# A change to a kernel

A Trainium2 kernel in raw Bass. Each change is traced through the code before it is run; then its result is given, and at the end why.

## The inputs

From the reference program:

~~~python
D_MODEL = 2048
BATCH = 1
SEQ = 256
DEPTH = 2
HEAD_DIM = 128
N_HEADS = D_MODEL // HEAD_DIM
BLOCK = 128
GRID_W = 64
ROW_WIN = 8
COL_WIN = 16
A_HEADS = N_HEADS // 2
B_HEADS = N_HEADS // 2
DIFF_QK_DIM = HEAD_DIM // 2
LAMBDA_INIT = 0.2
C_HEADS = N_HEADS // 2
C_PATTERNS = ((128, 1), (512, 4), (2048, 16))
C_GROUPS = len(C_PATTERNS)
D_HEADS = N_HEADS // 2
D_KV_HEADS = D_HEADS // 4
D_HALF_WINDOW = 128
ROPE_THETA = 500000.0
ROPE_FRACTION = 4
RMS_EPS = 1e-6
NEG_INF = -1e30
EVEN_IN_WIDTHS = (
    A_HEADS * HEAD_DIM, A_HEADS * HEAD_DIM, A_HEADS * HEAD_DIM, A_HEADS * HEAD_DIM,
    B_HEADS * 2 * DIFF_QK_DIM, B_HEADS * 2 * DIFF_QK_DIM, B_HEADS * HEAD_DIM, B_HEADS * HEAD_DIM,
)
EVEN_OUT = A_HEADS * HEAD_DIM + B_HEADS * HEAD_DIM
ODD_OUT = C_HEADS * HEAD_DIM + D_HEADS * HEAD_DIM
kernel_name = "hybrid_natten_diff_dilated_swa_encoder"
_drawn_inputs = setup_inputs
def setup_inputs(seed: int = 0) -> dict:
    key = jax.random.key(seed)
    ks = jax.random.split(key, 16)
    d = D_MODEL
    def nrm(k, shape, scale):
        return jax.random.normal(k, shape, jnp.float32) * scale
    even_in = sum(EVEN_IN_WIDTHS)
    odd_in = sum(ODD_IN_WIDTHS)
    return {
        "x": nrm(ks[0], (BATCH, SEQ, D_MODEL), 1.0),
        "l0_pre_g": 1.0 + nrm(ks[1], (d,), 0.05),
        "l0_w_in": nrm(ks[2], (d, even_in), d ** -0.5),
        "l0_rpb": nrm(ks[3], (A_HEADS, 2 * ROW_WIN - 1, 2 * COL_WIN - 1), 0.5),
        "l0_lam_q1": nrm(ks[4], (DIFF_QK_DIM,), 0.1),
        "l0_lam_k1": nrm(ks[5], (DIFF_QK_DIM,), 0.1),
        "l0_lam_q2": nrm(ks[6], (DIFF_QK_DIM,), 0.1),
        "l0_lam_k2": nrm(ks[7], (DIFF_QK_DIM,), 0.1),
        "l0_subln_g": 1.0 + nrm(ks[8], (HEAD_DIM,), 0.05),
        "l0_w_out": nrm(ks[9], (EVEN_OUT, d), EVEN_OUT ** -0.5),
        "l0_post_g": 1.0 + nrm(ks[10], (d,), 0.05),
        "l1_pre_g": 1.0 + nrm(ks[11], (d,), 0.05),
        "l1_w_in": nrm(ks[12], (d, odd_in), d ** -0.5),
        "l1_sink": nrm(ks[13], (D_HEADS,), 1.0),
        "l1_w_out": nrm(ks[14], (ODD_OUT, d), ODD_OUT ** -0.5),
        "l1_post_g": 1.0 + nrm(ks[15], (d,), 0.05),
    }
def setup_inputs(seed=0):
    import zlib
    import numpy as np
    out = dict(_drawn_inputs(seed))
    spreads = {}
    factors = {'l1_sink': 8.0}
    for name, (base, spread) in spreads.items():
        noise = np.random.default_rng([zlib.crc32(name.encode()), seed]).standard_normal(out[name].shape)
        drawn = base * np.exp(spread * noise) if base else spread * noise
        out[name] = jnp.asarray(drawn.astype(out[name].dtype))
    for name, factor in factors.items():
        out[name] = (out[name] * factor).astype(out[name].dtype)
    return out
~~~

## The kernel

This version passes the check below. Parts that the changes do not touch are left out, as marked.

~~~python
from contextlib import ExitStack
import numpy as np
import concourse.bass as bass
from concourse import mybir
ALU = mybir.AluOpType
ACT = mybir.ActivationFunctionType
AX_X = mybir.AxisListType.X
F32 = mybir.dt.float32
F32R = mybir.dt.float32r
P = 128
SEQ = 256
D_MODEL = 2048
NT = SEQ // P
KT = D_MODEL // P
NB = 512
CK = 4
CHUNKS = KT // CK
HEAD = 128
UH = NB // HEAD
BODY = 3 * CHUNKS
RAW = 4
SPLIT = 3
NEG = -1.0e30
EPS = 1e-6
OUT_BLOCKS = D_MODEL // NB
GRID_W = 64
ROWS = SEQ // GRID_W
RPB_R, RPB_C = 15, 31
SCALE = HEAD ** -0.5
SCALE_B = (HEAD // 2) ** -0.5
LAMBDA_INIT = 0.2
CREDIT = 1
CREDITED = ("o_full", "o_taken", "pt_full", "pt_ready", "probs_ready", "unit_done", "o_squared", "roped")
BODIES = (5, 8)
LAYER_CHUNKS = [n * BODY + CHUNKS + OUT_BLOCKS * CHUNKS for n in BODIES]
CHUNK0 = (0, LAYER_CHUNKS[0])
ALL_CHUNKS = sum(LAYER_CHUNKS)
OUT_ORDER = ([(0, c) for c in range(3)] + [(1, c) for c in range(3)] + [(0, 3), (1, 3)]
             + [(2, c) for c in range(4)] + [(3, c) for c in range(4)])
OUT_SET = (1, 2, 0, 1)
START = ((0, 0), (1, 0), (0, 1), (1, 1), (2, 0), (2, 1), (3, 0), (3, 1))
GATE_SLOTS = (0, 1, 3, 5)
TURN_SLOTS = (2, 4, 5, 7)
OUT_SLOTS = tuple(CHUNKS + OUT_ORDER.index((n, 3)) + 1 for n in range(OUT_BLOCKS - 1))
LAST = CHUNKS + len(OUT_ORDER) - 1
RS_WAITS = {(0, 0): 1, (0, 2): 2, (1, 0): 3}
HEADS = (16, 48)
UNITS = (4, 11)
PROJ0 = (0, 3 * BODIES[0] + 1)
PARTS = ((0, 0), (0, 1), (1, 0))
CONST_COLS = {}
# ... lines 52 to 56 left out
CONST_N = _at
class Unit:
    def __init__(self, kind, layer, body, index, step=0, mask=None):
        self.kind, self.layer, self.mask = kind, layer, mask
        self.step = step
        self.body = body + step
        self.index = index + step
        self.heads = 8 if kind == "D" else UH
    def head(self, j):
        return CREDIT + UH * self.index + j
    def plain(self, j):
        return UH * self.index + j - (2 * UH if self.layer else 0)
    def diff(self, j):
        return UH * self.index + j - 2 * UH
    def at(self, j):
        return 5 + 2 * j if self.kind == "D" else 5 + 4 * j
    def fills(self, h):
        if self.kind == "D":
            return {2: (0, 1), 3: (2, 3), 4: (4,)}.get(h, ())
        return {2: (0, 1), 4: (2, 3)}.get(h, ())
    def stages(self, h, *offsets):
        return [j for j in range(self.heads) if h - self.at(j) in offsets]
ATTENTION = [
# ... lines 80 to 83 left out
def build(nc, weights, x_turned, x_nat, x_perm, consts, identity, pre_g, post_g, rpb, lam, subln, sink, out):
    with ExitStack() as ctx:
        def sb(name, shape, dt=F32):
            return ctx.enter_context(nc.sbuf_tensor(name, shape, dt))
        def sem(name):
            return ctx.enter_context(nc.semaphore(name))
        credit = sb("credit", [P, len(CREDITED)])
        raw = sb("raw", [P, RAW, CK * NB])
# ... lines 92 to 94 left out
        act_lo = sb("act_lo", [P, KT, SEQ], F32R)
        unit = sb("unit", [P, 3, NT, NB])
        mix = sb("mix", [P, NT, D_MODEL])
        resid = sb("resid", [P, NT, D_MODEL])
        qT = [sb(f"qT_{part}", [P, UH * SEQ], F32R) for part in ("hi", "lo")]
        kT = [sb(f"kT_{part}", [P, UH * SEQ], F32R) for part in ("hi", "lo")]
        scores = sb("scores", [P, 2, NT * SEQ])
        probs = sb("probs", [P, 2, NT * SEQ])
        late_k = sb("late_k", [P, SEQ])
        pT = sb("pT", [P, 2 * SEQ])
        unit_out = sb("unit_out", [P, NT, NB])
        ident = sb("ident", [P, P])
        cst = sb("cst", [P, CONST_N])
        postg = sb("postg", [P, D_MODEL])
        preg = sb("preg", [P, 2, KT])
        rope_c = sb("rope_c", [P, 256])
        rope_s = sb("rope_s", [P, 256])
# ... lines 112 to 149 left out
        scores_flat = scores[:, :, :].rearrange("p a n -> p (a n)")
        probs_flat = probs[:, :, :].rearrange("p a n -> p (a n)")
        unit_out_flat = unit_out[:, :, :].rearrange("p t n -> p (t n)")
        acc = [[ctx.enter_context(nc.psum_tensor(f"acc{s}_{t}", [P, NB], F32)) for t in range(NT)]
               for s in range(3)]
        bank = [ctx.enter_context(nc.psum_tensor(f"bank_{n}", [P, NB], F32)) for n in ("x", "y")]
        X, Y = bank
        names = ("ident_in consts_in preg_in vecs_in resid_in postg_in out_sent "
                 "nat_in first_in first_hi first_lo hi_ready lo_ready chunk_used tile_done proj_ready roped rope_a "
                 "turn_full turn_hi turn_taken qk_full qk_hi qk_ready "
                 "s_full masked maxed negm_ready probs_ready sink_ready "
                 "map0_full map1_full map0_max map1_max map0_neg map1_neg map0_exp map1_exp b_inv b_w b_scaled "
                 "pt_full pt_ready o_full o_squared o_taken unit_done "
                 "m_new m_diff m_exp m_wsum m_scaled "
                 "pre_sq pre_sum pre_var pre_std pre_rdy lam_p lam_s lam_e bias_rdy "
                 "y_sq y_scaled y_sum y_var y_std y_rdy "
                 "rs_v rs_s rs_rdy tanh_done gate_u gate_done").split()
        S = {n: sem(n) for n in names}
        x_in = [sem(f"x_in{h}") for h in range(2 * CHUNKS)]
        x_new = [sem(f"x_new{t}") for t in range(NT)]
        landed = [sem(f"landed{i}") for i in range(RAW)]
        bias_in_two = [sem(f"bias_in_two{i}") for i in range(UH)]
        def const(name):
            a, n = CONST_COLS[name]
            return cst[:, a:a + n]
        def loops(eng, layer):
            yield None, 0, 0
            for kind, lay, body, index, count, mask in ATTENTION:
                if lay != layer:
                    continue
                if count == 1:
                    yield Unit(kind, lay, body, index, 0, mask), body, 0
                else:
                    with eng.Fori(0, count) as i:
                        yield Unit(kind, lay, body, index, i, mask), body, i
        def qk_parts(u, f):
            if u.kind == "D" and f in (2, 3):
                return None
            if u.kind == "D" and f == 4:
                return kT[0][:, 0:SEQ], kT[1][:, 0:SEQ], SEQ
            return *(v[:, f % 2 * NB:(f % 2 + 1) * NB] for v in (qT, kT)[f // 2]), NB
        block = ctx.enter_context(nc.Block())
        @block.sync
        def _(sp):
            def load_x(h):
                sp.dma_start(xT[:, 2 * h:2 * h + 2, :], x_turned[:, 2 * h:2 * h + 2, :]).then_inc(x_in[h], 16)
            for half in range(2):
                load_x(half)
                cols = slice(half * CK * NB // 2, (half + 1) * CK * NB // 2)
                sp.dma_start(raw[:, 0, cols], weights[0][:, cols]).then_inc((S["first_in"], landed[0])[half], 16)
            for c in range(1, RAW):
                sp.dma_start(raw[:, c, :], weights[c]).then_inc(landed[c], 16)
                load_x(2 * c)
                load_x(2 * c + 1)
            with sp.Fori(1, ALL_CHUNKS // RAW) as n:
                src = [sp.snap(n * RAW + r) for r in range(RAW)]
                free = [sp.snap(n * RAW + r - RAW + 1) for r in range(RAW)]
                for r in range(RAW):
                    sp.wait_ge(S["lo_ready"], free[r])
                    sp.dma_start(raw[:, r, :], weights[bass.ds(src[r], 1)].rearrange("a p n -> p (a n)")).then_inc(
                        landed[r], 16)
            for t in range(NT):
                for n in range(OUT_BLOCKS):
                    cols = slice(n * NB, (n + 1) * NB)
                    sp.wait_ge(x_new[t], OUT_BLOCKS + n + 1)
                    sp.dma_start(out[t * P:(t + 1) * P, cols], resid[:, t, cols]).then_inc(S["out_sent"], 16)
            sp.wait_ge(S["out_sent"], 16 * NT * OUT_BLOCKS)
        @block.gpsimd
        def _(pool):
            for n, name in enumerate(CREDITED):
                pool.memset(credit[:, n:n + 1], 0.0).then_inc(S[name], CREDIT)
            pool.wait_ge(x_in[-1], 16)
            pool.dma_start(cst[:, :], consts).then_inc(S["consts_in"], 16)
            pool.dma_start(lamv[:, :, :].rearrange("p a b -> p (a b)"), lam.partition_broadcast(P)).then_inc(
                S["vecs_in"], 16)
            pool.dma_start(subg[:, :], subln.partition_broadcast(P)).then_inc(S["vecs_in"], 16)
            pool.dma_start(sinkb[:, :], sink.partition_broadcast(P)).then_inc(S["vecs_in"], 16)
            for h in range(8):
                for t in range(NT):
                    for half in range(2):
                        r = 2 * t + half
                        src = bass.AP(rpb.tensor, h * RPB_R * RPB_C + (7 - r) * RPB_C + 15 - (GRID_W - 1),
                                      [[1, GRID_W], [RPB_C, ROWS], [1, GRID_W]])
                        at = (h * NT + t) * SEQ
                        pool.dma_start(bias_in[half * 64:half * 64 + 64, at:at + SEQ].rearrange(
                            "p (j k) -> p j k", j=ROWS), src).then_inc(bias_in_two[h // 2], 16)
            pool.wait_ge(S["pre_sq"], NT)
            pool.dma_start(postg[:, :], post_g[0].partition_broadcast(P)).then_inc(S["postg_in"], 16)
            def rotate(u, k, blk, cols, group):
                width = group // 4
                groups = cols // group
                shape = [P, NT, groups, width]
                v = unit[:, blk, :, 0:cols].rearrange("p t (g c) -> p t g c", c=group)
                cos, sin = (const(f"{name}{u.layer}").rearrange("p (t c) -> p t c", t=NT).unsqueeze(2)
                            for name in ("cos", "sin"))
                rc, rs = (a[:, 0:NT * groups * width].rearrange("p (t g c) -> p t g c", t=NT, c=width)
                          for a in (rope_c, rope_s))
                h = width // 2
                idx = (slice(None),) * 3
                first, second, whole = idx + (slice(0, h),), idx + (slice(h, width),), idx + (slice(0, width),)
                count = 2 * (u.index - 2) + k
                pool.tensor_tensor(rc, v[whole], cos.to_broadcast(shape), ALU.mult).then_inc(S["rope_a"], 1)
                pool.tensor_tensor(rs[first], v[second], sin[first].to_broadcast(shape[:3] + [h]),
                                   ALU.mult).then_inc(S["rope_a"], 1)
                pool.tensor_tensor(rs[second], v[first], sin[second].to_broadcast(shape[:3] + [h]),
                                   ALU.mult).then_inc(S["rope_a"], 1)
                pool.wait_ge(S["rope_a"], 3 * count + 3)
                pool.tensor_tensor(v[whole], rc, rs, ALU.add).then_inc(S["roped"], 1)
            pool.wait_ge(S["consts_in"], 16)
            for layer in range(2):
                for u, _, _ in loops(pool, layer):
                    if u is None or u.kind == "A":
                        continue
                    turns = ((0, NB), (1, NB), (2, 2 * HEAD)) if u.kind == "D" else ((0, NB), (1, NB))
                    for k, (blk, cols) in enumerate(turns):
                        pool.wait_ge(S["proj_ready"], PROJ0[layer] + 3 * u.body - 2 + k)
                        pool.wait_ge(S["roped"], CREDIT + 2 * (u.index - 2) + k)
                        rotate(u, k, blk, cols, HEAD // 2 if layer == 0 else HEAD)
                if layer == 0:
                    pool.wait_ge(S["masked"], 2 * UH)
                    for t in range(NT):
                        pool.dma_start(resid[:, t, :], x_perm[t * P:(t + 1) * P, :]).then_inc(S["resid_in"], 16)
            pool.wait_ge(x_new[1], OUT_BLOCKS)
            pool.dma_start(postg[:, :], post_g[1].partition_broadcast(P)).then_inc(S["postg_in"], 16)
        @block.tensor
        def _(pe):
            def products(g, buf, places, tiles, first, done=None, lower=None):
                if places[0] == (0, 0):
                    pe.wait_ge(S["lo_ready"], g + 1)
                terms = [(kk, t, act_hi, w) for kk, t in places for w in (w_hi, w_lo)]
                terms += [(kk, t, act_lo, w_hi) for kk, t in places]
                for n, (kk, t, a, w) in enumerate(terms):
                    if lower is not None and n == 2 * len(places):
                        pe.wait_ge(S["turn_taken"], lower)
                    kt = first + kk
                    m = nc.tensor.matmul(tiles[t][:, :], a[:, kt, t * P:(t + 1) * P], w[:, buf, kk * NB:(kk + 1) * NB],
# ... lines 286 to 289 left out
            def half_chunk(g, buf, half, tiles, first, lower=None):
                products(g, buf, [(kk, t) for kk in (2 * half, 2 * half + 1) for t in range(NT)], tiles, first,
                         S["chunk_used"] if half == 1 else None, lower)
            def tile_chunk(g, buf, t, tiles, first, lower=None, first_done=None):
                products(g, buf, [(kk, t) for kk in range(CK)], tiles, first,
                         S["chunk_used"] if t == 1 else first_done, lower)
# ... lines 296 to 307 left out
            def turn(f, srcs):
                if f >= 2:
                    pe.wait_ge(S["turn_taken"], f - 1)
                for n, src in enumerate(srcs):
                    m = nc.tensor.transpose(bank[f % 2][:, n * P:(n + 1) * P], src, ident[:, :])
                m.then_inc(S["turn_full"], 1)
            def turn_x(k):
                c, t = START[k]
                pe.wait_ge(x_new[t], c + 1)
                turn(16 + k, [resid[:, t, kt * P:(kt + 1) * P] for kt in range(c * CK, (c + 1) * CK)])
            def turn_mix(layer, c, f):
                if f == 0:
                    pe.wait_ge(S["gate_done"], 4 * layer + c + 1)
                k = 2 * c + f
                turn(16 * layer + 8 + k,
                     [mix[:, t, kt * P:(kt + 1) * P] for kt in (2 * k, 2 * k + 1) for t in range(NT)])
            def qk_fills(u, fills):
                for f in fills:
                    if u.kind == "D":
                        blk, h0 = ((0, 0), (0, 2), (1, 0), (1, 2), (2, 0))[f]
                        need = (1, 1, 2, 2, 3)[f]
                    else:
                        blk, h0 = ((0, 0), (0, 2), (1, 0), (1, 2))[f]
                        need = (1, 1, 2, 2)[f]
                    if f == 0 and u.kind == "A":
                        pe.wait_ge(S["ident_in"], 16)
                    if f == 0:
                        pe.wait_ge(S["turn_taken"], 16 * u.layer + 8)
                        pe.wait_ge(S["o_taken"], u.head(0))
                    if f >= 2:
                        pe.wait_ge(S["qk_ready"], 4 * u.index + f - 1)
                    if u.kind == "A":
                        pe.wait_ge(S["proj_ready"], PROJ0[0] + 3 * (u.body - 1) + need)
                    else:
                        pe.wait_ge(S["roped"], CREDIT + 2 * (u.index - 2) + need)
                    for n, (h, t) in enumerate(((h0, 0), (h0, 1), (h0 + 1, 0), (h0 + 1, 1))):
                        m = nc.tensor.transpose(bank[f % 2][:, n * P:(n + 1) * P],
                                                unit[:, blk, t, h * HEAD:(h + 1) * HEAD], ident[:, :])
                    m.then_inc(S["qk_full"], 1)
            def score(u, j):
                jk = j // UH if u.kind == "D" else j
                pe.wait_ge(S["qk_ready"], 4 * u.index + (5 if u.kind == "D" else 4))
                if j > 0:
                    pe.wait_ge(S["masked"], u.plain(j))
                for t in range(NT):
                    keys, cols = ((slice(jk * SEQ + t * P, jk * SEQ + (t + 1) * P), slice(t * P, (t + 1) * P))
                                  if u.kind == "G" else
                                  (slice(jk * SEQ, (jk + 1) * SEQ), slice(t * SEQ, (t + 1) * SEQ)))
                    mine = slice(j % UH * SEQ + t * P, j % UH * SEQ + (t + 1) * P)
                    if j >= UH:
                        m = nc.tensor.matmul(Y[:, cols], unit_out_flat[:, mine], late_k[:, :], start=True, stop=True)
                        continue
                    for n, (a, b) in enumerate(PARTS):
                        m = nc.tensor.matmul(Y[:, cols], qT[a][:, mine], kT[b][:, keys],
                                             start=(n == 0), stop=(n == len(PARTS) - 1))
                m.then_inc(S["s_full"], 1)
            def score_map(u, j, c):
                if c == 0:
                    pe.wait_ge(S["qk_ready"], 4 * u.index + 4)
                    if j > 0:
                        pe.wait_ge(S["map0_exp"], u.diff(j))
                else:
                    if j > 0:
                        pe.wait_ge(S["o_taken"], u.head(j))
                rows = slice(64 * c, 64 * c + 64)
                for t in range(NT):
                    for n, (a, b) in enumerate(PARTS):
                        m = nc.tensor.matmul((Y, X)[c][:, t * SEQ:(t + 1) * SEQ],
                                             qT[a][rows, j * SEQ + t * P:j * SEQ + (t + 1) * P],
                                             kT[b][rows, j * SEQ:(j + 1) * SEQ], start=(n == 0), stop=(n == len(PARTS) - 1))
                m.then_inc(S[f"map{c}_full"], 1)
            def turn_probs(u, j):
                p = probs[:, j % 2, :]
                pe.wait_ge(S["probs_ready"], u.head(j) + 1)
                if j > 0:
                    pe.wait_ge(S["o_taken"], u.head(j))
                for t in range(NT):
                    for k in range(1 if u.kind == "G" else NT):
                        w, at = (P, t * P) if u.kind == "G" else (SEQ, k * SEQ + t * P)
                        m = nc.tensor.transpose(X[:, at:at + P], p[:, t * w + k * P:t * w + (k + 1) * P], ident[:, :])
                m.then_inc(S["pt_full"], 1)
            def weigh(u, j):
                pe.wait_ge(S["pt_ready"], u.head(j) + 1)
                if j == 0:
                    pe.wait_ge(S["proj_ready"], PROJ0[u.layer] + 3 * u.body)
                col = 2 * HEAD + (j // UH) * HEAD if u.kind == "D" else j * HEAD
                for t in range(NT):
                    if u.kind == "G":
                        m = nc.tensor.matmul(X[:, t * P:(t + 1) * P], pT[:, t * P:(t + 1) * P],
                                             unit[:, 2, t, col:col + HEAD], start=True, stop=True)
                    else:
                        for k in range(NT):
                            m = nc.tensor.matmul(X[:, t * P:(t + 1) * P], pT[:, k * SEQ + t * P:k * SEQ + (t + 1) * P],
                                                 unit[:, 2, k, col:col + HEAD], start=(k == 0), stop=(k == NT - 1))
                m.then_inc(S["o_full"], 1)
            def attention(u, h):
                if u is None:
                    return
                qk_fills(u, u.fills(h))
                for j in u.stages(h, 4):
                    weigh(u, j)
                for j in u.stages(h, 0):
                    if u.kind == "B":
                        score_map(u, j, 0)
                    else:
                        score(u, j)
                if u.kind == "B":
                    for j in u.stages(h, 1):
                        score_map(u, j, 1)
                for j in u.stages(h, 3):
                    turn_probs(u, j)
            for layer in range(2):
# ... lines 420 to 445 left out
                B = BODIES[layer]
# ... lines 447 to 473 left out
        def _(act):
# ... lines 475 to 489 left out
            def take(chunks, blk, dst):
                act.wait_ge(S["chunk_used"], chunks)
                for t in range(NT):
                    m = nc.scalar.activation(dst[:, t, :], acc[blk][t][:, :], ACT.Copy, scale=pre_r[:, t:t + 1])
                m.then_inc(S["proj_ready"], 1)
            def exps(u, j):
# ... lines 496 to 498 left out
                if j == 0:
                    act.wait_ge(S["unit_done"], CREDIT + u.index)
                    act.wait_ge(S["pt_full"], u.head(0))
                w = P if u.kind == "G" else SEQ
                for t in range(NT):
# ... lines 504 to 510 left out
            def exps_map(u, j, c):
                act.wait_ge(S[f"map{c}_neg"], u.diff(j) + 1)
                act.wait_ge(S["probs_ready"], u.head(j))
                for t in range(NT):
                    m = nc.scalar.activation(scores[:, c, t * SEQ:(t + 1) * SEQ], bank[1 - c][:, t * SEQ:(t + 1) * SEQ],
                                             ACT.Exp, bias=bneg[:, c, t:t + 1], scale=SCALE_B,
                                             accum_out=bsum[:, c, t:t + 1])
                m.then_inc(S[f"map{c}_exp"], 1)
            def take_qk(u, f):
                parts = qk_parts(u, f)
                if parts is None:
                    return
                act.wait_ge(S["qk_full"], 4 * u.index + f + 1)
                hi, _, n = parts
                nc.scalar.activation(hi, bank[f % 2][:, 0:n], ACT.Copy).then_inc(S["qk_hi"], 1)
            def attention(u, h):
                if u is None:
                    return
                for f in u.fills(h):
                    take_qk(u, f)
                if u.kind == "B":
                    for j in u.stages(h, 4):
                        act.wait_ge(S["o_full"], u.head(j) + 1)
                        act.wait_ge(S["o_squared"], CREDIT + u.diff(j))
                        if j == 0:
                            act.wait_ge(S["unit_done"], CREDIT + u.index)
                        for t in range(NT):
                            m = nc.scalar.activation(X[:, (NT + t) * P:(NT + t + 1) * P], X[:, t * P:(t + 1) * P], ACT.Square,
                                                     accum_out=usum[:, 2 * j + t:2 * j + t + 1])
                        m.then_inc(S["o_squared"], 1)
                    for j in u.stages(h, 1):
                        exps_map(u, j, 0)
                        exps_map(u, j, 1)
                else:
                    for j in u.stages(h, 1):
                        exps(u, j)
                if u.kind == "G" and h == 2 * BODY - 1:
                    act.wait_ge(S["m_diff"], u.index - 5)
                    nc.scalar.activation(wexp[:, :, :], dexp[:, :, :], ACT.Exp).then_inc(S["m_exp"], 1)
# ... lines 550 to 594 left out
            for layer in range(2):
# ... lines 596 to 600 left out
                for u, b, i in loops(act, layer):
                    for s in range(BODY):
                        if s in ((5, 8) if u is None else (0, 4, 8)):
# ... lines 604 to 606 left out
                            if u is not None and s == 0:
                                act.wait_ge(S["o_full"], u.head(0))
                            if u is not None and s > 0:
                                act.wait_ge(S["qk_full"], 4 * u.index + s // 2)
                            take(CHUNK0[layer] + BODY * (b + i) + s // CHUNKS * CHUNKS, blk, unit[:, blk, :, :])
                        if u is None and 1 <= 2 * s <= 6:
                            turned(16 * layer + 2 * s + 1, layer)
# ... lines 614 to 638 left out
                def out_root(t):
                    act.wait_ge(S["y_var"], NT * layer + t + 1)
                    nc.scalar.activation(std[:, t:t + 1], var[:, t:t + 1], ACT.Sqrt).then_inc(S["y_std"], 1)
# ... lines 642 to 678 left out
        def _(dve):
# ... lines 680 to 692 left out
            def turned(f, layer):
# ... lines 694 to 700 left out
                if 16 <= f < 24:
                    c, t = START[f - 16]
                    tile = slice(t * P, (t + 1) * P)
                    for kk in range(CK):
                        kt = c * CK + kk
                        m = nc.vector.scalar_tensor_tensor(act_lo[:, kt, tile], bank[f % 2][:, kk * P:(kk + 1) * P],
                                                           preg[:, 1, kt:kt + 1], act_hi[:, kt, tile].bitcast(F32),
                                                           ALU.mult, ALU.subtract)
                    m.then_inc(S["turn_taken"], 1)
                    return
                for n in range(2):
# ... lines 712 to 717 left out
                    else:
                        m = nc.vector.tensor_tensor(lo, src, hi, ALU.subtract)
                m.then_inc(S["turn_taken"], 1)
            def take_qk(u, f):
                parts = qk_parts(u, f)
                if parts is None:
                    dve.wait_ge(S["qk_full"], 4 * u.index + f + 1)
                    nc.vector.tensor_copy(unit_out_flat[:, f % 2 * NB:(f % 2 + 1) * NB], bank[f % 2][:, :]).then_inc(
                        S["qk_ready"], 1)
                    return
                hi, lo, n = parts
                dve.wait_ge(S["qk_hi"], 4 * u.index + (3 if f == 4 else f + 1))
                if f == 4:
                    nc.vector.tensor_copy(late_k[:, :], bank[0][:, n:2 * n])
                nc.vector.tensor_tensor(lo, bank[f % 2][:, 0:n], hi.bitcast(F32), ALU.subtract).then_inc(S["qk_ready"], 1)
            def mask_and_max(u, j):
                w = P if u.kind == "G" else SEQ
                dve.wait_ge(S["s_full"], u.plain(j) + 1)
                if u.kind == "A" and j == 0:
                    dve.wait_ge(S["bias_rdy"], UH)
                dve.wait_ge(S["probs_ready"], u.head(j) - 1 if j else u.head(0))
                dst = scores[:, j % 2, 0:NT * w]
                if u.kind == "G":
# ... lines 741 to 790 left out
            def take_out(u, j):
                dve.wait_ge(S["o_full"], u.head(j) + 1)
                src = X[:, 0:NT * HEAD].rearrange("p (t d) -> p t d", t=NT)
                if u.kind == "G":
                    dst = unit_out[:, :, j * HEAD:(j + 1) * HEAD]
                elif u.kind == "D":
                    dst = mix[:, :, 2 * NB + j * HEAD:2 * NB + (j + 1) * HEAD]
                elif u.kind == "W":
                    dst = mix[:, :, bass.ds(NB * u.step + j * HEAD, HEAD)]
                else:
                    dst = mix[:, :, bass.ds(NB * u.index + j * HEAD, HEAD)]
                if u.kind == "B":
                    dve.wait_ge(S["o_squared"], CREDIT + u.diff(j) + 1)
                    weights_of_d = subg[:, :].unsqueeze(1).to_broadcast([P, NT, HEAD])
                    nc.vector.tensor_tensor(dst, src, weights_of_d, ALU.mult).then_inc(S["o_taken"], 1)
                else:
                    nc.vector.tensor_scalar(dst, src, 1.0, None, ALU.mult).then_inc(S["o_taken"], 1)
# ... lines 808 to 847 left out
            def attention(u, h):
                if u is None:
                    return
                for f in u.fills(h):
                    take_qk(u, f)
                for j in u.stages(h, 4):
                    take_out(u, j)
                if u.kind == "B":
                    for j in u.stages(h, 0):
                        max_map(u, j, 0)
                    for j in u.stages(h, 1):
                        max_map(u, j, 1)
                    for j in u.stages(h, 2):
                        combine(u, j)
                else:
                    for j in u.stages(h, 0):
                        mask_and_max(u, j)
                for j in u.stages(h, 3):
                    take_pT(u, j)
                if h == 2 * BODY - 1:
                    close(u)
# ... lines 869 to 874 left out
                nc.vector.scalar_tensor_tensor(probs_flat, scores_flat, 1.0, src, ALU.add, ALU.mult).then_inc(S["gate_u"], 1)
# ... lines 876 to 1015 left out
    for layer, (half, order) in enumerate(((8, np.arange(SEQ)), (16, tok))):
# ... lines 1017 to 1022 left out
def token_order():
    return np.arange(SEQ).reshape(16, 4, 4).transpose(2, 1, 0).reshape(-1)
# ... lines 1025 to 1041 left out
def kernel(**inputs):
# ... lines 1043 to 1046 left out
    rows = x["x"].reshape(SEQ, D_MODEL)
# ... lines 1048 to 1064 left out
    args = [nc.dram_tensor(k, v.shape, mybir.dt.from_np(v.dtype), kind="ExternalInput").ap() for k, v in arrays.items()]
    out = nc.dram_tensor("out_0", (SEQ, D_MODEL), F32, kind="ExternalOutput").ap()
# ... lines 1067 to 1072 left out
~~~

## The check

Each version is built for the chip and then run in the instruction-level simulator with its race detector on. The run must end, and the outputs must be finite and agree with the reference within bounds. A version can fail by a data race, a semaphore race, a deadlock, NaN or inf, wrong values, a read of memory that it has not written, or a refusal by the build. The simulator fills memory that was never written with NaN and refuses most reads of bytes that still belong to an earlier tile.

## Change 1, to the kernel above

~~~diff
--- before.py
+++ after.py
@@ -20,6 +20,9 @@
 BODY = 3 * CHUNKS
 RAW = 4
 SPLIT = 3
+QUAD = 32
+QUADS = P // QUAD
+QK_DMAS = 16 * QUADS * QUADS
 NEG = -1.0e30
 EPS = 1e-6
 OUT_BLOCKS = D_MODEL // NB
@@ -69,11 +72,7 @@
     def diff(self, j):
         return UH * self.index + j - 2 * UH
     def at(self, j):
-        return 5 + 2 * j if self.kind == "D" else 5 + 4 * j
-    def fills(self, h):
-        if self.kind == "D":
-            return {2: (0, 1), 3: (2, 3), 4: (4,)}.get(h, ())
-        return {2: (0, 1), 4: (2, 3)}.get(h, ())
+        return 5 + 2 * j if self.kind == "D" else 6 + 4 * j
     def stages(self, h, *offsets):
         return [j for j in range(self.heads) if h - self.at(j) in offsets]
 ATTENTION = [
@@ -95,16 +94,29 @@
         act_lo = sb("act_lo", [P, KT, SEQ], F32R)
         unit = sb("unit", [P, 3, NT, NB])
         mix = sb("mix", [P, NT, D_MODEL])
+        with nc.sbuf_tensor("split_q", [P, 2, 2, NT * UH, P], F32R) as split_q:
+            pass
         resid = sb("resid", [P, NT, D_MODEL])
-        qT = [sb(f"qT_{part}", [P, UH * SEQ], F32R) for part in ("hi", "lo")]
-        kT = [sb(f"kT_{part}", [P, UH * SEQ], F32R) for part in ("hi", "lo")]
+        with nc.sbuf_tensor("g_q", [P, NT * UH, P], F32) as g_q:
+            pass
+        with nc.sbuf_tensor("q_hi", [P, 2, NT * UH, P], F32R) as q_hi:
+            pass
+        sb("q_room", [P, NT * UH, P], F32R)
+        k_hi = sb("k_hi", [P, QUADS, NT * UH * QUAD], F32R)
+        with nc.sbuf_tensor("qk_raw", [P, QUADS, 2, NT * UH * QUAD], F32) as qk_raw:
+            pass
+        qk_low = sb("qk_low", [P, QUADS, 2, NT * UH * QUAD], F32R)
+        k_lo = qk_low[:, :, 1, :]
         scores = sb("scores", [P, 2, NT * SEQ])
         probs = sb("probs", [P, 2, NT * SEQ])
-        late_k = sb("late_k", [P, SEQ])
         pT = sb("pT", [P, 2 * SEQ])
+        with nc.sbuf_tensor("shared_k", [P, 2, 2 * SEQ], F32R) as shared_k:
+            pass
         unit_out = sb("unit_out", [P, NT, NB])
         ident = sb("ident", [P, P])
         cst = sb("cst", [P, CONST_N])
+        with nc.sbuf_tensor("q_lo", [P, 2, NT * UH, P], F32R) as q_lo:
+            pass
         postg = sb("postg", [P, D_MODEL])
         preg = sb("preg", [P, 2, KT])
         rope_c = sb("rope_c", [P, 256])
@@ -150,20 +162,21 @@
         scores_flat = scores[:, :, :].rearrange("p a n -> p (a n)")
         probs_flat = probs[:, :, :].rearrange("p a n -> p (a n)")
         unit_out_flat = unit_out[:, :, :].rearrange("p t n -> p (t n)")
+        blocks = postg[:, :].rearrange("p (j b n) -> p j b n", j=QUADS, b=2)
         acc = [[ctx.enter_context(nc.psum_tensor(f"acc{s}_{t}", [P, NB], F32)) for t in range(NT)]
                for s in range(3)]
         bank = [ctx.enter_context(nc.psum_tensor(f"bank_{n}", [P, NB], F32)) for n in ("x", "y")]
         X, Y = bank
         names = ("ident_in consts_in preg_in vecs_in resid_in postg_in out_sent "
                  "nat_in first_in first_hi first_lo hi_ready lo_ready chunk_used tile_done proj_ready roped rope_a "
-                 "turn_full turn_hi turn_taken qk_full qk_hi qk_ready "
+                 "turn_full turn_hi turn_taken qk_turned qk_in qk_hi qk_ready k_full k_split k_ready g_ready "
                  "s_full masked maxed negm_ready probs_ready sink_ready "
                  "map0_full map1_full map0_max map1_max map0_neg map1_neg map0_exp map1_exp b_inv b_w b_scaled "
                  "pt_full pt_ready o_full o_squared o_taken unit_done "
                  "m_new m_diff m_exp m_wsum m_scaled "
                  "pre_sq pre_sum pre_var pre_std pre_rdy lam_p lam_s lam_e bias_rdy "
                  "y_sq y_scaled y_sum y_var y_std y_rdy "
-                 "rs_v rs_s rs_rdy tanh_done gate_u gate_done").split()
+                 "rs_v rs_s rs_rdy tanh_done gate_u gate_done q_zeroed").split()
         S = {n: sem(n) for n in names}
         x_in = [sem(f"x_in{h}") for h in range(2 * CHUNKS)]
         x_new = [sem(f"x_new{t}") for t in range(NT)]
@@ -182,12 +195,14 @@
                 else:
                     with eng.Fori(0, count) as i:
                         yield Unit(kind, lay, body, index, i, mask), body, i
-        def qk_parts(u, f):
-            if u.kind == "D" and f in (2, 3):
-                return None
-            if u.kind == "D" and f == 4:
-                return kT[0][:, 0:SEQ], kT[1][:, 0:SEQ], SEQ
-            return *(v[:, f % 2 * NB:(f % 2 + 1) * NB] for v in (qT, kT)[f // 2]), NB
+        def keys_of(src, j):
+            return src.rearrange("p a (t h c) -> p t h a c", t=NT, h=UH)[:, :, j, :, :]
+        def by_quads(dst):
+            return dst.rearrange("p n (a c) -> p a n c", a=QUADS)
+        def raw_quads(blk, rows=slice(0, P)):
+            return qk_raw[rows, :, blk, :].rearrange("p a (n c) -> p a n c", c=QUAD)
+        def split_units(u):
+            return u.index - 4 if u.kind == "D" else u.index
         block = ctx.enter_context(nc.Block())
         @block.sync
         def _(sp):
@@ -201,13 +216,32 @@
                 sp.dma_start(raw[:, c, :], weights[c]).then_inc(landed[c], 16)
                 load_x(2 * c)
                 load_x(2 * c + 1)
-            with sp.Fori(1, ALL_CHUNKS // RAW) as n:
-                src = [sp.snap(n * RAW + r) for r in range(RAW)]
-                free = [sp.snap(n * RAW + r - RAW + 1) for r in range(RAW)]
-                for r in range(RAW):
-                    sp.wait_ge(S["lo_ready"], free[r])
-                    sp.dma_start(raw[:, r, :], weights[bass.ds(src[r], 1)].rearrange("a p n -> p (a n)")).then_inc(
-                        landed[r], 16)
+            def load(at, i=0):
+                if at >= ALL_CHUNKS:
+                    return
+                sp.wait_ge(S["lo_ready"], at + BODY * i - RAW + 1)
+                if isinstance(i, int):
+                    src = weights[at + BODY * i]
+                else:
+                    src = weights[bass.ds(sp.snap(i * BODY + at), 1)].rearrange("a p n -> p (a n)")
+                sp.dma_start(raw[:, at % RAW, :], src).then_inc(landed[at % RAW], 16)
+            def gather(u):
+                sp.wait_ge(S["qk_turned"], u.index + 1)
+                for a in range(QUADS):
+                    for j in range(QUADS):
+                        sp.dma_start(qk_raw[j * QUAD:(j + 1) * QUAD, a, :, :], blocks[a * QUAD:(a + 1) * QUAD, j, :, :]).then_inc(
+                            S["qk_in"], 16)
+            for layer in range(2):
+                if layer == 0:
+                    for at in (RAW, RAW + 1):
+                        load(at)
+                for u, b, i in loops(sp, layer):
+                    if u is not None:
+                        gather(u)
+                    for s in range(BODY):
+                        load(CHUNK0[layer] + BODY * b + s + 2 + RAW, i)
+                for s in range(CHUNKS + len(OUT_ORDER)):
+                    load(CHUNK0[layer] + BODY * BODIES[layer] + s + 2 + RAW)
             for t in range(NT):
                 for n in range(OUT_BLOCKS):
                     cols = slice(n * NB, (n + 1) * NB)
@@ -233,8 +267,6 @@
                         at = (h * NT + t) * SEQ
                         pool.dma_start(bias_in[half * 64:half * 64 + 64, at:at + SEQ].rearrange(
                             "p (j k) -> p j k", j=ROWS), src).then_inc(bias_in_two[h // 2], 16)
-            pool.wait_ge(S["pre_sq"], NT)
-            pool.dma_start(postg[:, :], post_g[0].partition_broadcast(P)).then_inc(S["postg_in"], 16)
             def rotate(u, k, blk, cols, group):
                 width = group // 4
                 groups = cols // group
@@ -255,6 +287,8 @@
                                    ALU.mult).then_inc(S["rope_a"], 1)
                 pool.wait_ge(S["rope_a"], 3 * count + 3)
                 pool.tensor_tensor(v[whole], rc, rs, ALU.add).then_inc(S["roped"], 1)
+            pool.wait_ge(S["masked"], 2 * UH)
+            pool.memset(split_q[:, :, :, :, :].rearrange("p c b a n -> p (c b a n)").bitcast(F32), 0.0).then_inc(S["q_zeroed"], 1)
             pool.wait_ge(S["consts_in"], 16)
             for layer in range(2):
                 for u, _, _ in loops(pool, layer):
@@ -266,10 +300,12 @@
                         pool.wait_ge(S["roped"], CREDIT + 2 * (u.index - 2) + k)
                         rotate(u, k, blk, cols, HEAD // 2 if layer == 0 else HEAD)
                 if layer == 0:
-                    pool.wait_ge(S["masked"], 2 * UH)
+                    pool.wait_ge(S["qk_in"], QK_DMAS * UNITS[0])
+                    pool.dma_start(postg[:, :], post_g[0].partition_broadcast(P)).then_inc(S["postg_in"], 16)
+                    pool.wait_ge(S["map1_full"], 2 * UH)
                     for t in range(NT):
                         pool.dma_start(resid[:, t, :], x_perm[t * P:(t + 1) * P, :]).then_inc(S["resid_in"], 16)
-            pool.wait_ge(x_new[1], OUT_BLOCKS)
+            pool.wait_ge(S["masked"], UH * 8)
             pool.dma_start(postg[:, :], post_g[1].partition_broadcast(P)).then_inc(S["postg_in"], 16)
         @block.tensor
         def _(pe):
@@ -321,60 +357,54 @@
                 k = 2 * c + f
                 turn(16 * layer + 8 + k,
                      [mix[:, t, kt * P:(kt + 1) * P] for kt in (2 * k, 2 * k + 1) for t in range(NT)])
-            def qk_fills(u, fills):
-                for f in fills:
-                    if u.kind == "D":
-                        blk, h0 = ((0, 0), (0, 2), (1, 0), (1, 2), (2, 0))[f]
-                        need = (1, 1, 2, 2, 3)[f]
-                    else:
-                        blk, h0 = ((0, 0), (0, 2), (1, 0), (1, 2))[f]
-                        need = (1, 1, 2, 2)[f]
-                    if f == 0 and u.kind == "A":
-                        pe.wait_ge(S["ident_in"], 16)
-                    if f == 0:
-                        pe.wait_ge(S["turn_taken"], 16 * u.layer + 8)
-                        pe.wait_ge(S["o_taken"], u.head(0))
-                    if f >= 2:
-                        pe.wait_ge(S["qk_ready"], 4 * u.index + f - 1)
-                    if u.kind == "A":
-                        pe.wait_ge(S["proj_ready"], PROJ0[0] + 3 * (u.body - 1) + need)
-                    else:
-                        pe.wait_ge(S["roped"], CREDIT + 2 * (u.index - 2) + need)
-                    for n, (h, t) in enumerate(((h0, 0), (h0, 1), (h0 + 1, 0), (h0 + 1, 1))):
-                        m = nc.tensor.transpose(bank[f % 2][:, n * P:(n + 1) * P],
-                                                unit[:, blk, t, h * HEAD:(h + 1) * HEAD], ident[:, :])
-                    m.then_inc(S["qk_full"], 1)
+            def turn_shared_k(u):
+                pe.wait_ge(S["roped"], CREDIT + 2 * (u.index - 2) + 3)
+                pe.wait_ge(S["o_taken"], u.head(0))
+                for n, (h, t) in enumerate(((0, 0), (0, 1), (1, 0), (1, 1))):
+                    m = nc.tensor.transpose(X[:, n * P:(n + 1) * P], unit[:, 2, t, h * HEAD:(h + 1) * HEAD], ident[:, :])
+                m.then_inc(S["k_full"], 1)
             def score(u, j):
-                jk = j // UH if u.kind == "D" else j
-                pe.wait_ge(S["qk_ready"], 4 * u.index + (5 if u.kind == "D" else 4))
+                if u.kind == "G":
+                    pe.wait_ge(S["g_ready"], u.index - 5)
+                elif u.kind == "D":
+                    pe.wait_ge(S["qk_ready"], 2 * split_units(u) + j // UH + 1)
+                    pe.wait_ge(S["k_ready"], 1)
+                else:
+                    pe.wait_ge(S["qk_ready"], 2 * split_units(u) + 2)
                 if j > 0:
                     pe.wait_ge(S["masked"], u.plain(j))
                 for t in range(NT):
-                    keys, cols = ((slice(jk * SEQ + t * P, jk * SEQ + (t + 1) * P), slice(t * P, (t + 1) * P))
-                                  if u.kind == "G" else
-                                  (slice(jk * SEQ, (jk + 1) * SEQ), slice(t * SEQ, (t + 1) * SEQ)))
-                    mine = slice(j % UH * SEQ + t * P, j % UH * SEQ + (t + 1) * P)
-                    if j >= UH:
-                        m = nc.tensor.matmul(Y[:, cols], unit_out_flat[:, mine], late_k[:, :], start=True, stop=True)
+                    mine = t * UH + j % UH
+                    if u.kind == "G":
+                        cols = slice(t * P, (t + 1) * P)
+                        m = nc.tensor.matmul(Y[:, cols].rearrange("p (a c) -> p a c", a=QUADS), g_q[:, mine, :],
+                                             keys_of(qk_raw[:, :, 1, :], j)[:, t, :, :], start=True, stop=True)
                         continue
+                    cols = slice(t * SEQ, (t + 1) * SEQ)
                     for n, (a, b) in enumerate(PARTS):
-                        m = nc.tensor.matmul(Y[:, cols], qT[a][:, mine], kT[b][:, keys],
-                                             start=(n == 0), stop=(n == len(PARTS) - 1))
+                        mine_part = (q_hi, q_lo)[a][:, j // UH, mine, :]
+                        if u.kind == "D":
+                            m = nc.tensor.matmul(Y[:, cols], mine_part,
+                                                 shared_k[:, b, j // UH * SEQ:(j // UH + 1) * SEQ],
+                                                 start=(n == 0), stop=(n == len(PARTS) - 1))
+                        else:
+                            m = nc.tensor.matmul(Y[:, cols].rearrange("p (t a c) -> p t a c", t=NT, a=QUADS),
+                                                 mine_part, keys_of((k_hi[:, :, :], k_lo)[b], j),
+                                                 start=(n == 0), stop=(n == len(PARTS) - 1))
                 m.then_inc(S["s_full"], 1)
             def score_map(u, j, c):
                 if c == 0:
-                    pe.wait_ge(S["qk_ready"], 4 * u.index + 4)
+                    pe.wait_ge(S["qk_ready"], 2 * split_units(u) + 2)
                     if j > 0:
                         pe.wait_ge(S["map0_exp"], u.diff(j))
                 else:
                     if j > 0:
                         pe.wait_ge(S["o_taken"], u.head(j))
-                rows = slice(64 * c, 64 * c + 64)
                 for t in range(NT):
                     for n, (a, b) in enumerate(PARTS):
-                        m = nc.tensor.matmul((Y, X)[c][:, t * SEQ:(t + 1) * SEQ],
-                                             qT[a][rows, j * SEQ + t * P:j * SEQ + (t + 1) * P],
-                                             kT[b][rows, j * SEQ:(j + 1) * SEQ], start=(n == 0), stop=(n == len(PARTS) - 1))
+                        m = nc.tensor.matmul((Y, X)[c][:, t * SEQ:(t + 1) * SEQ].rearrange("p (t a c) -> p t a c", t=NT, a=QUADS),
+                                             split_q[:, c, a, t * UH + j, :],
+                                             keys_of((k_hi[:, :, :], k_lo)[b], j), start=(n == 0), stop=(n == len(PARTS) - 1))
                 m.then_inc(S[f"map{c}_full"], 1)
             def turn_probs(u, j):
                 p = probs[:, j % 2, :]
@@ -403,7 +433,8 @@
             def attention(u, h):
                 if u is None:
                     return
-                qk_fills(u, u.fills(h))
+                if u.kind == "D" and h == 4:
+                    turn_shared_k(u)
                 for j in u.stages(h, 4):
                     weigh(u, j)
                 for j in u.stages(h, 0):
@@ -516,18 +547,31 @@
                                              ACT.Exp, bias=bneg[:, c, t:t + 1], scale=SCALE_B,
                                              accum_out=bsum[:, c, t:t + 1])
                 m.then_inc(S[f"map{c}_exp"], 1)
-            def take_qk(u, f):
-                parts = qk_parts(u, f)
-                if parts is None:
-                    return
-                act.wait_ge(S["qk_full"], 4 * u.index + f + 1)
-                hi, _, n = parts
-                nc.scalar.activation(hi, bank[f % 2][:, 0:n], ACT.Copy).then_inc(S["qk_hi"], 1)
+            def split_qk_hi(u):
+                act.wait_ge(S["qk_in"], QK_DMAS * u.index + QK_DMAS)
+                if u.kind == "B":
+                    act.wait_ge(S["q_zeroed"], 1)
+                    for c in range(2):
+                        rows = slice(64 * c, 64 * c + 64)
+                        m = nc.scalar.activation(by_quads(split_q[rows, c, 0, :, :]), raw_quads(0, rows), ACT.Copy)
+                    m.then_inc(S["qk_hi"], 1)
+                elif u.kind == "G":
+                    nc.scalar.activation(by_quads(g_q[:, :, :]), raw_quads(0), ACT.Copy).then_inc(S["g_ready"], 1)
+                    return
+                else:
+                    nc.scalar.activation(by_quads(q_hi[:, 0, :, :]), raw_quads(0), ACT.Copy).then_inc(S["qk_hi"], 1)
+                if u.kind == "D":
+                    nc.scalar.activation(by_quads(q_hi[:, 1, :, :]), raw_quads(1), ACT.Copy).then_inc(S["qk_hi"], 1)
+                else:
+                    nc.scalar.activation(k_hi[:, :, :], qk_raw[:, :, 1, :], ACT.Copy).then_inc(S["qk_hi"], 1)
             def attention(u, h):
                 if u is None:
                     return
-                for f in u.fills(h):
-                    take_qk(u, f)
+                if h == 4:
+                    split_qk_hi(u)
+                if h == 4 and u.kind == "D":
+                    act.wait_ge(S["k_full"], 1)
+                    nc.scalar.activation(shared_k[:, 0, :], X[:, :], ACT.Copy).then_inc(S["k_split"], 1)
                 if u.kind == "B":
                     for j in u.stages(h, 4):
                         act.wait_ge(S["o_full"], u.head(j) + 1)
@@ -607,7 +651,7 @@
                             if u is not None and s == 0:
                                 act.wait_ge(S["o_full"], u.head(0))
                             if u is not None and s > 0:
-                                act.wait_ge(S["qk_full"], 4 * u.index + s // 2)
+                                act.wait_ge(S["qk_turned"], u.index + 1)
                             take(CHUNK0[layer] + BODY * (b + i) + s // CHUNKS * CHUNKS, blk, unit[:, blk, :, :])
                         if u is None and 1 <= 2 * s <= 6:
                             turned(16 * layer + 2 * s + 1, layer)
@@ -718,18 +762,29 @@
                     else:
                         m = nc.vector.tensor_tensor(lo, src, hi, ALU.subtract)
                 m.then_inc(S["turn_taken"], 1)
-            def take_qk(u, f):
-                parts = qk_parts(u, f)
-                if parts is None:
-                    dve.wait_ge(S["qk_full"], 4 * u.index + f + 1)
-                    nc.vector.tensor_copy(unit_out_flat[:, f % 2 * NB:(f % 2 + 1) * NB], bank[f % 2][:, :]).then_inc(
-                        S["qk_ready"], 1)
-                    return
-                hi, lo, n = parts
-                dve.wait_ge(S["qk_hi"], 4 * u.index + (3 if f == 4 else f + 1))
-                if f == 4:
-                    nc.vector.tensor_copy(late_k[:, :], bank[0][:, n:2 * n])
-                nc.vector.tensor_tensor(lo, bank[f % 2][:, 0:n], hi.bitcast(F32), ALU.subtract).then_inc(S["qk_ready"], 1)
+            def turn_qk(u):
+                if u.kind == "A":
+                    dve.wait_ge(S["proj_ready"], PROJ0[0] + 3 * (u.body - 1) + 2)
+                else:
+                    dve.wait_ge(S["roped"], CREDIT + 2 * (u.index - 2) + 2)
+                for blk in range(2):
+                    m = nc.vector.transpose(blocks[:, :, blk, :].rearrange("p j (n c) -> p j n c", c=QUAD),
+                                            unit[:, blk, :, :].rearrange("p t (h j c) -> p j (t h) c", j=QUADS, c=QUAD))
+                m.then_inc(S["qk_turned"], 1)
+            def split_qk_lo(u):
+                for blk in range(2):
+                    dve.wait_ge(S["qk_hi"], 2 * split_units(u) + blk + 1)
+                    if u.kind == "B" and blk == 0:
+                        for c in range(2):
+                            rows = slice(64 * c, 64 * c + 64)
+                            m = nc.vector.tensor_tensor(by_quads(split_q[rows, c, 1, :, :]), raw_quads(0, rows),
+                                                        by_quads(split_q[rows, c, 0, :, :].bitcast(F32)), ALU.subtract)
+                    elif blk == 0 or u.kind == "D":
+                        m = nc.vector.tensor_tensor(by_quads(q_lo[:, blk, :, :]), raw_quads(blk),
+                                                    by_quads(q_hi[:, blk, :, :].bitcast(F32)), ALU.subtract)
+                    else:
+                        m = nc.vector.tensor_tensor(k_lo, qk_raw[:, :, 1, :], k_hi[:, :, :].bitcast(F32), ALU.subtract)
+                    m.then_inc(S["qk_ready"], 1)
             def mask_and_max(u, j):
                 w = P if u.kind == "G" else SEQ
                 dve.wait_ge(S["s_full"], u.plain(j) + 1)
@@ -848,8 +903,14 @@
             def attention(u, h):
                 if u is None:
                     return
-                for f in u.fills(h):
-                    take_qk(u, f)
+                if h == 0:
+                    turn_qk(u)
+                if h == (4 if u.kind == "D" else 5) and u.kind != "G":
+                    split_qk_lo(u)
+                if h == 4 and u.kind == "D":
+                    dve.wait_ge(S["k_split"], 1)
+                    nc.vector.tensor_tensor(shared_k[:, 1, :], X[:, :], shared_k[:, 0, :].bitcast(F32), ALU.subtract).then_inc(
+                        S["k_ready"], 1)
                 for j in u.stages(h, 4):
                     take_out(u, j)
                 if u.kind == "B":
~~~

### Trace

1. The hunks in order.
 - Constants: QUAD=32, QUADS=4, QK_DMAS=16·4·4=256.
 - `Unit`: heads of non-D units start at h=6; `fills` goes.
 - Buffers: released allocations lie under later ones: `split_q` under `resid`; `g_q` and `q_hi` under `q_room` and `k_hi`; `qk_raw` under `qk_low`; `shared_k` under `unit_out`; `q_lo` under `postg`. `qT`, `kT`, `late_k` go.
 - `blocks` views `postg`; new semaphores `qk_turned`, `qk_in`, `k_full`, `k_split`, `k_ready`, `g_ready`, `q_zeroed`; `qk_full` goes.
 - Helpers `keys_of`, `by_quads`, `raw_quads`, `split_units`.
 - sync: weight loads per slot, plus `gather`.
 - gpsimd: zero `split_q`; both `postg` loads and the `resid` load get other waits.
 - tensor: `qk_fills` goes; `turn_shared_k`, `score`, `score_map` use new operands and key patterns.
 - scalar: `split_qk_hi`, the `shared_k` copy, and a `qk_turned` wait before `take`.
 - vector: `turn_qk`, `split_qk_lo`, and the low part of `shared_k`.

2. Sizes per partition. `split_q` is 2·2·8·128·4=16384 B and `resid` is 2·2048·4=16384. `q_hi` is 8192, `q_room`+`k_hi` 4096+4096. `qk_raw` and `qk_low` are 8192 each. `shared_k` is 4096, `unit_out` 4096. `q_lo` is 2·8·128·4=8192, `postg` 2048·4=8192. Each overlay ends where its cover ends.

3. Does the new turn give the right layout? VectorE transposes 32×32 blocks, as the Trainium skill's VectorE page states. `blocks[32a+c, j, n, r]` holds `unit[32a+r]` at column 128h+32j+c. The DMA puts it at `qk_raw[32j+c, a, blk, 32n+r]`: feature on the partition, token 128t+32a+r. `keys_of` walks t, a, c, which is token order. `by_quads` places query column 32a+c. The layout is right. The DMA takes partitions from dim 0 only, on both sides.

4. Unit numbering. The table is left out. `UNITS=(4,11)`, `BODIES=(5,8)`, `g_ready >= u.index-5` and `split_units` give A at 0,1; B at 2,3; W at 4,5; G at 6 to 9; D at 10. D's `split_units` is 6, and the six earlier split units leave `qk_ready` at 12. D's j=0 wait of 13 and j=4 wait of 14 agree. For A index 0, `score` waits 2, given by `split_qk_lo` once `qk_hi` is 1 and then 2.

5. `qk_in`: one gather adds 16·16=256. Unit 0 waits 256, unit 5 waits 1536, D waits 2816. Can two gathers overlap on it? Gather u+1 waits `qk_turned`, raised by VectorE after its work on unit u, which for split units waited `qk_hi`, hence `qk_in`; for G it waited `s_full`, hence `g_ready`, hence `qk_in`. The full count stands before the next gather starts.

6. `qk_raw` over `k_lo`: could the next gather overwrite keys PE still reads? `turn_qk(u+1)` follows VectorE's waits on every `s_full` or mapped score of u, so those matmuls are complete. `blocks` over an earlier `q_lo` closes by the same chain. `k_lo` is written from the same bytes at the same positions, an in-place elementwise subtraction.

7. `split_q`: gpsimd waits `masked >= 8` (both A units), zeroes it, and scalar waits `q_zeroed` before filling its quadrants. Rows 64c to 64c+63 are filled and the rest stay zero, so a full 128-row product gives one map. `resid` is loaded after `map1_full >= 8`; each map0 product precedes the last map1 product on PE. MATMULs complete in program order per the Trainium skill's TensorE page. That overlay holds. Earlier users of the `resid` bytes are in left-out lines.

8. Could gpsimd stall, waiting `masked` 8 before rotating unit 2? Unit 1 is A and needs no `roped`. Its scores need `proj_ready` and the gather. Unit 2's rotation starts late, but no printed wait turns back on it.

9. sync queue: `load(4)` and `load(5)` come first, then slot s loads chunk s+6, waiting `lo_ready >= at-3`. A gather stands ahead of the unit's loads: for unit 0 (body 1) chunks up to 12-1+6=17 are issued before it. `turn_qk(0)` needs q and k of the previous body, so nothing later. No cycle shows. `BODY` is a multiple of RAW, so the slot number holds under the loop.

10. The removed `qk_fills` carried waits on `ident_in`, `turn_taken`, `o_taken`, `qk_full`. X and Y reuse: the first score follows `qk_ready`, raised by VectorE behind its earlier bank readers; `turn_shared_k` waits `o_taken`. The `ident_in` wait was the only printed one, and PE now first uses `ident` in `turn_probs`. PE lines are left out there, so whether another wait exists is open.

11. `shared_k` over `unit_out`: scalar writes it at D's h=4 after `qk_in` 2816, which follows `qk_turned` 11, raised after VectorE's `close` of unit 9. Its high part reaches VectorE through `k_split`, and `score` waits `k_ready`. Ordered.

12. First `postg` load: gpsimd waits `qk_in >= 256·4`. All four layer-0 gathers have landed. `q_lo` was used only by A (B uses `split_q`), whose scores ended before. This load is safe.

13. Second `postg` load: `pool.wait_ge(S["masked"], UH * 8)`, that is 32. By `plain`, A gives 1 to 8, W 9 to 16, G 17 to 32; D's head 0 has `plain(0)`=32 and raises it to 33, D's last to 40. So 32 is reached at the last mask of unit 9, before D has scored at all. What else holds the load back? Gpsimd must first issue D's rotations, the last one waiting `proj_ready` for D's v block, taken by scalar at s=0 under `o_full >= head(0)`. None of these waits on `qk_turned` 11, on D's gather, or on D's `s_full`.

14. Who uses those bytes then? `turn_qk(D)` writes `blocks` after `roped` has the two q blocks only. Sync's 16 gather DMAs read `blocks`. `split_qk_lo(D)` writes `q_lo[:, 0]` and `q_lo[:, 1]`, the full 8192 B, and PE reads `q_lo` in every D score, j=0 to 7. The DMA of `post_g[1]` is ordered against none of them. If it lands early, the splits overwrite the gains; if late, the low query parts become gains of about 1. The Trainium skill's DMA page gives only the completion semaphore as an order, and nothing here waits for `postg_in` before the splits.

15. Weighing. Aliasing inside layer 0, counts and layouts agree with one another. The fault found is the second `postg` load, released at 32 while D's use of the bytes runs to the last D score at 40. The missing order holds on every schedule, so the race detector is expected to report it before the output comparison could show wrong values. The open `ident_in` question would give the same kind of failure only if nothing else orders PE behind that load. Forecast: a data race on the bytes shared by `postg`, `blocks` and `q_lo` in the D unit.

Verdict before the run: it fails with a data race (chance of passing: 10 in 100).

### Result

The version failed with a data race.

~~~text
RaceCondition: Single-core race (core 0)
WRITE(postg) without proper synchronization with prior op WRITE(postg) which is DVE instruction #686, but this WRITE is only synchronized with DVE instructions through #674. The current op is SDMA packets on SWDGE queue 0 (qPoolDynamic) engines 0,1,2,3,4,5,6,7,8,9,10,11,12,13,14,15 (#39 on engine 0).
Prior Instruction I-8181 : DVE StreamTranspose wait:S[roped]>=19 out=[dt.float32@postg_set:[[2048, 128], [512, 4], [1, 256]]] in=[dt.float32@unit_set:[[3072, 128], [32, 4], [128, 8], [1, 32]]] 
Current Instruction I-1155 :  PL DMACopy wait:S[masked]>=32 out=[dt.float32@postg_set:[[2048, 128], [1, 2048]]] in=[dt.float32@post_g_set+2048:[[0, 128], [1, 2048]]] queue=qPoolDynamic mode=Copy oob_is_err=True cce_op=AluOpType.bypass single_packet=False ant_dge_precooked=False  update:S[postg_in]+=16
~~~

## Trying a fix

Steps 13 and 14 found it. Instruction I-1155 is the `post_g[1]` load, released at `masked` 32; I-8181 is D's `turn_qk`, waiting `roped` 19. The load needs an order after the turn, D's gather, the `q_lo` splits and the last of 40 `s_full` increments.

~~~diff
--- before.py
+++ after.py
@@ -306,5 +306,5 @@
                     for t in range(NT):
                         pool.dma_start(resid[:, t, :], x_perm[t * P:(t + 1) * P, :]).then_inc(S["resid_in"], 16)
-            pool.wait_ge(S["masked"], UH * 8)
+            pool.wait_ge(S["s_full"], UH * 10)
             pool.dma_start(postg[:, :], post_g[1].partition_broadcast(P)).then_inc(S["postg_in"], 16)
         @block.tensor
~~~

The last score of D raises `s_full` to 8+8+16+8=40. It follows both `qk_ready` waits, hence the splits, the gather and the turn, and every matmul that reads `q_lo`. No printed D step waits for the second `postg_in`, so no cycle shows. The count cannot be passed early. The remaining risk is a fault later in layer 1 that the race hid, or a left-out wait on `postg_in` ahead of D; both look small. Chance of passing: 84 in 100.

The patched version passed the check.

The run confirms that waiting for `s_full` at 40 removes the race and brings no deadlock in the simulator; the patched version was not run on a chip. It cures the fault: D's last score is the last use of these bytes before the gains, so no order is surplus. It gives up overlapping the second `postg` load with D's scoring. The total 8+8+16+8 rests on the left-out `ATTENTION` table, as placed in step 4.

## Why change 1 failed

A refill of reused bytes must be ordered after every earlier writer and reader of them, here through semaphores that those accesses lead to. That rule comes from the message and the code. Before the change `postg` shared no bytes with unit D's work, so a wait tied to layer 0's end, `x_new[1]` at `OUT_BLOCKS`, was enough. The change laid `q_lo` and `blocks` over `postg` and replaced that wait with `masked` at 32, which unit D's accesses do not raise. A chip would be exposed as well: here engines and DMAs are ordered only by semaphores, so gains could replace turned values or low query parts.

The trace in hindsight. Steps 13 and 14 decided it. The message names the `turn_qk` write, the first of the conflicts listed there. Step 10 is false in one item: `qk_fills` did not wait on `qk_full`, it raised it; its other waits, which the step does not list, were on `qk_ready`, `proj_ready` and `roped`. Step 10 also says that the first score follows `qk_ready`, but for G units `score` waits for `g_ready`, raised by ScalarE after `qk_in`. Neither point touches the verdict. The placement of units in step 4 rested on the left-out `ATTENTION` table; the printed `roped` wait of 19 agrees with D at index 10. Step 10 left open whether `ident_in` is still waited for on TensorE; the patched version differs from the failing one only in the wait before the second `postg` load, and its run reports no race there. Step 7's doubt about earlier users of the `resid` bytes also passed the check.

To carry over. When a change lays new scratch over a buffer that a later DMA refills, recount that DMA's semaphore wait against the last reader and writer of the new use, including the final unit, not the last unit before it.
